# A change to a kernel

A Trainium2 kernel in Tile. Each change is traced through the code before it is run; then its result is given, and at the end why.

## The inputs

From the reference program:

~~~python
D_MODEL = 1024
BATCH = 1
SEQ = 256
DEPTH = 2
D_FF = 2816
FFN_RES_SCALE = 0.5
RMS_EPS = 1e-6
PLE_DIM = 256
QBLK = 128
A_HEADS = 8
A_KV_HEADS = 2
A_GROUP = A_HEADS // A_KV_HEADS
A_HEAD_DIM = 64
WINDOW = 128
B_HEADS = 8
B_Q_LORA = 256
B_KV_LORA = 128
B_NOPE_DIM = 64
B_ROPE_DIM = 32
B_V_DIM = 64
ROPE_THETA = 10000.0
C_HEADS = 16
C_HEAD_DIM = 64
FORGET_BIAS_CENTER = 3.0
N_EVEN = (DEPTH + 1) // 2
N_ODD = DEPTH // 2
EVEN_IN_SPLITS = (A_HEADS * A_HEAD_DIM, A_KV_HEADS * A_HEAD_DIM, A_KV_HEADS * A_HEAD_DIM, B_Q_LORA, B_KV_LORA, B_ROPE_DIM)
EVEN_IN_DIM = A_HEADS * A_HEAD_DIM + 2 * A_KV_HEADS * A_HEAD_DIM + B_Q_LORA + B_KV_LORA + B_ROPE_DIM
EVEN_MIX_DIM = A_HEADS * A_HEAD_DIM + B_HEADS * B_V_DIM
ODD_MIX_DIM = C_HEADS * C_HEAD_DIM
ODD_IN_DIM = 3 * ODD_MIX_DIM + C_HEADS
DEPTH_2 = 1
N_MEM = 256
EPS = 1e-6
NEG = -1e30
MOBA_HEADS = 8
MOBA_HD = 64
MOBA_WIDTH = MOBA_HEADS * MOBA_HD
MOBA_BLOCK = 256
MOBA_TOPK = 3
Q_CHUNK = 128
GMLP_GROUPS = 8
def setup_inputs(seed=0):
    out = dict(first_inputs(seed))
    for name, value in second_inputs(seed + 1).items():
        if name != "x":
            out[name + "_2"] = value
    return out
def setup_inputs(seed=0):
    import zlib
    import numpy as np
    out = dict(_drawn_inputs(seed))
    spreads = {}
    factors = {'ple_norm': 2.811,
     'ev_sinks': 3.7,
     'ev_cq_norm': 4.412,
     'ev_ckv_norm': 3.123,
     'norm_mix_g_2': 4.866,
     'gmlp_norm_g_2': 8.0,
     'norm_xa_g_2': 8.0,
     'norm_mem_g_2': 8.0,
     'norm_ffn_g_2': 30.88,
     'final_g_2': 31.968}
    for name, (base, spread) in spreads.items():
        noise = np.random.default_rng([zlib.crc32(name.encode()), seed]).standard_normal(out[name].shape)
        drawn = base * np.exp(spread * noise) if base else spread * noise
        out[name] = __import__('jax').numpy.asarray(drawn.astype(out[name].dtype))
    for name, factor in factors.items():
        out[name] = (out[name] * factor).astype(out[name].dtype)
    return out
~~~

## The kernel

This version passes the check below. Parts that the changes do not touch are left out, as marked.

~~~python
import numpy as np
import concourse.bass as bass
import concourse.tile as tile
from concourse import mybir
F = mybir.dt.float32
R = mybir.dt.float32r
I32 = mybir.dt.int32
U32 = mybir.dt.uint32
I16 = mybir.dt.int16
B16 = mybir.dt.bfloat16
H16 = mybir.dt.float16
AF = mybir.ActivationFunctionType
OP = mybir.AluOpType
AX = mybir.AxisListType
D = 1024
S = 256
FF = 2816
NCH = FF // 256
# ... lines 19 to 40 left out
def size(dt):
    return 2 if dt in (I16, B16, H16) else 4
class Buf:
    __slots__ = ("shape", "dt", "tag", "slot", "space", "real")
    def __init__(self, shape, dt, tag, slot, space):
        self.shape, self.dt, self.tag, self.slot, self.space, self.real = list(shape), dt, tag, slot, space, None
class View:
    __slots__ = ("buf", "ops", "rows", "at", "dtype")
    def __init__(self, buf, ops, rows, at, dtype):
        self.buf, self.ops, self.rows, self.at, self.dtype = buf, ops, rows, at, dtype
    @property
    def shape(self):
        return (self.rows, *self.at.shape)
    def then(self, name, a, k, at, rows=None, dtype=None):
        return View(self.buf, self.ops + ((name, a, k),), rows or self.rows, at, dtype or self.dtype)
    def __getitem__(self, i):
        i = i if isinstance(i, tuple) else (i,)
        return self.then("__getitem__", (i,), {}, self.at[i[1:]], len(range(self.rows)[i[0]]))
    def unsqueeze(self, i):
        return self.then("unsqueeze", (i,), {}, np.expand_dims(self.at, i - 1))
    def to_broadcast(self, shape):
        return self.then("to_broadcast", (list(shape),), {}, np.broadcast_to(self.at, shape[1:]))
    def bitcast(self, dt):
        a, old, new = self.at, size(self.dtype), size(dt)
        if new < old:
            a = np.stack([a, a + new], -1).reshape(*a.shape[:-1], -1)
        elif new > old:
            a = a[..., ::new // old]
        return self.then("bitcast", (dt,), {}, a, dtype=dt)
    def rearrange(self, pattern, **sizes):
        def parse(side):
            out, group = [], None
            for w in side.replace("(", " ( ").replace(")", " ) ").split():
                if w == "(":
                    group = []
                elif w == ")":
                    out, group = out + [group], None
                elif group is None:
                    out.append([w])
                else:
                    group.append(w)
            return out[1:]
        left, right = (parse(s) for s in pattern.split("->"))
        n = dict(sizes)
        for names, d in zip(left, self.at.shape):
            known = int(np.prod([n[x] for x in names if x in n]))
            for x in names:
                n.setdefault(x, d // known)
        flat = [x for g in left for x in g]
        a = self.at.reshape([n[x] for x in flat]).transpose([flat.index(x) for g in right for x in g])
        return self.then("rearrange", (pattern,), sizes, a.reshape([int(np.prod([n[x] for x in g])) for g in right]))
    def parts(self):
        return np.unique(self.at // 256).tolist()
    def get(self):
        x = self.buf.real
        for name, a, k in self.ops:
            x = getattr(x, name)(*a, **k)
        return x
class Dram(View):
    __slots__ = ()
    def then(self, name, a, k, *_):
        return Dram(self.buf, self.ops + ((name, a, k),), 1, self.at, self.dtype)
    def __getitem__(self, i):
        return self.then("__getitem__", (i,), {})
    def rearrange(self, pattern, **sizes):
        return self.then("rearrange", (pattern,), sizes)
class Ins:
    __slots__ = ("eng", "op", "a", "k", "outs", "reads", "group")
    def __init__(self, eng, op, a, k, outs, reads, group):
        self.eng, self.op, self.a, self.k, self.outs, self.reads, self.group = eng, op, a, k, outs, reads, group
    def emit(self, nc):
        real = {k: v.get() if isinstance(v, View) else v for k, v in self.k.items()}
        return getattr(getattr(nc, self.eng), self.op)(*[v.get() if isinstance(v, View) else v for v in self.a], **real)
class Recorder:
    def __init__(self):
        self.ins, self.group, self.count = [], 0, {}
    def __getattr__(self, engine):
        if engine.startswith("__"):
            raise AttributeError(engine)
        return Engine(self, engine)
    def tile(self, shape, dt, tag, bufs, space):
        k = self.count[tag] = self.count.get(tag, -1) + 1
        b = Buf(shape, dt, tag, k % bufs, space)
        if space == "dr":
            return Dram(b, (), 1, np.zeros(1, int), dt)
        at = (np.arange(int(np.prod(shape[1:]))) * size(dt)).reshape(shape[1:])
        return View(b, (), shape[0], at, dt)
class Engine:
    def __init__(self, rec, name):
        self.rec, self.name = rec, name
    def __getattr__(self, method):
        def call(*a, **k):
            outs = [k[x] for x in ("out", "accum_out") if x in k] + ([] if "out" in k else [a[0]])
            reads = [x for x in (*a, *k.values()) if isinstance(x, View) and not any(x is y for y in outs)]
# ... lines 135 to 140 stand in the diff
        self.fn, self.cost, self.blocks, self.deps, self.side = fn, cost, list(blocks), list(deps), side
        self.back = back
        self.piece, self.end = None, 1e9
def cut(x, w):
    return x.rearrange("p (a b) -> p a b", b=w)
def gap(cost):
    return Unit(None, cost)
def close(units):
    out, wait = [], 0.0
    for u in units:
        if u.fn is None:
            wait += u.cost
            continue
        if wait and out:
            u.deps.append((out[-1], wait))
        wait = 0.0
# ... lines 157 to 159 left out
        out.append(u)
    return out
class Body:
    def __init__(self, tc, ap):
        self.tc, self.nc, self.ap = tc, Recorder(), ap
        self.ev, self.od, self.xa, self.m2, self.pe, self.xu = {}, {}, {}, {}, {}, {}
    def sb(self, shape, dt, tag, bufs=1):
        return self.nc.tile(shape, dt, tag, bufs, "sb")
    def slot(self, tag, bufs, n, dt=F):
        return self.sb([128, n], dt, tag, bufs)
    def short(self, dt=F):
        return self.slot("s", 10, 512, dt)
    def ps(self, shape, tag):
        bufs = 2 if tag[0] == "a" else 1
        full = self.nc.tile([128, 512], F, tag, bufs, "ps")
# ... lines 175 to 178 left out
        elif len(shape) == 4:
            v = v.rearrange("p (a b c) -> p a b c", a=shape[1], b=shape[2])
        return v
    def defer(self, fn, wait=0.0):
        self.pending.append((self.end + wait, fn))
# ... lines 184 to 188 left out
    def lin(self, t, key, nk, cols, getx, tag, done, group=None):
# ... lines 190 to 192 left out
        for k0 in range(0, nk, per):
            ks = list(range(k0, min(nk, k0 + per)))
            def fn(wv, ks=ks):
                if ks[0] == 0:
                    st["ps"] = self.ps([128, w], tag)
# ... lines 198 to 200 left out
                if ks[-1] == nk - 1:
                    self.defer(lambda: done(st["ps"]))
            yield Unit(fn, 3 * w * len(ks) / 2380.0, [(key, k, tuple(cols)) for k in ks])
    def lin2(self, t, key, nk, getx, tags, done, last_split=True):
        st = {}
        n = nk - 2 if last_split else nk
        for k in range(n):
            def fn(wv, k=k):
# ... lines 209 to 213 left out
                if k == nk - 1:
                    self.defer(lambda: (done(0, st[0]), done(1, st[1])))
            yield Unit(fn, 1.28, [(key, k, ((0, 512),)), (key, k, ((512, 512),))])
        if not last_split:
            return
        for hf in range(2):
            def fn(wv, hf=hf):
                if nk == 2:
                    st[hf] = self.ps([128, 512], tags[hf])
                for i, k in enumerate((nk - 2, nk - 1)):
                    xh, xl = getx(k)
                    self.mm3(st[hf], xh, xl, wv[i][0], wv[i][1], k == 0, k == nk - 1)
                self.defer(lambda: done(hf, st[hf]))
            yield Unit(fn, 1.28, [(key, nk - 2, ((512 * hf, 512),)), (key, nk - 1, ((512 * hf, 512),))])
    def rsqrt(self, ss, n, out, g=None):
        g = g or self.nc.gpsimd
        w = self.sb([128, 4], F, "rsq", 3)
        g.tensor_scalar(w[:, 0:1], ss, 1.0 / n, EPS, op0=OP.mult, op1=OP.add)
        g.tensor_scalar(w[:, 2:3].bitcast(I32), w[:, 0:1].bitcast(I32), -0.5, float(0x5F3759DF),
                        op0=OP.mult, op1=OP.add)
        g.tensor_scalar(w[:, 1:2], w[:, 0:1], -0.5, None, op0=OP.mult)
        y = w[:, 2:3]
        for i in range(3):
            g.tensor_scalar(w[:, 3:4], y, y, w[:, 1:2], op0=OP.mult, op1=OP.mult)
            z = out if i == 2 else w[:, 2:3]
            g.tensor_scalar(z, w[:, 3:4], 1.5, y, op0=OP.add, op1=OP.mult)
    def rsqrt2(self, ss, ns, out):
# ... lines 241 to 243 left out
        for i in range(2):
            g.tensor_scalar(v[:, i:i + 1], ss[:, i:i + 1], 1.0 / ns[i], EPS, op0=OP.mult, op1=OP.add)
        g.tensor_scalar(out.bitcast(I32), v.bitcast(I32), -0.5, float(0x5F3759DF), op0=OP.mult, op1=OP.add)
        g.tensor_scalar(xh, v, -0.5, None, op0=OP.mult)
        for i in range(3):
            g.tensor_tensor(u, out, out, op=OP.mult)
            g.tensor_tensor(u, u, xh, op=OP.mult)
            g.tensor_scalar(u, u, 1.5, None, op0=OP.add)
            g.tensor_tensor(out, out, u, op=OP.mult)
    def split_T(self, src, n, dh, dl, tag, gain=None, scale=None):
        nc = self.nc
        tp = self.ps([128, n, 128], tag)
        for j in range(n):
            nc.tensor.transpose(tp[:, j, :], src[:, 128 * j:128 * j + 128], self.ident)
        if gain is None:
            if scale is None:
                nc.scalar.activation(dh, tp, AF.Copy)
                nc.vector.tensor_tensor(dl, tp, dh.bitcast(F), op=OP.subtract)
            else:
                nc.scalar.activation(dh, tp, AF.Copy, scale=scale)
                nc.vector.scalar_tensor_tensor(dl, tp, scale, dh.bitcast(F), op0=OP.mult, op1=OP.subtract)
        else:
            for j in range(n):
                nc.scalar.activation(dh[:, j, :], tp[:, j, :], AF.Copy, scale=gain[:, j:j + 1])
            for j in range(n):
                nc.vector.scalar_tensor_tensor(dl[:, j, :], tp[:, j, :], gain[:, j:j + 1],
                                               dh[:, j, :].bitcast(F), op0=OP.mult, op1=OP.subtract)
# ... lines 271 to 275 left out
    def sumsq(self, src, n, ss=None):
        ss = self.sb([128, 1], F, "ss", 4) if ss is None else ss
        self.nc.scalar.activation(self.slot("junk", 1, 512).bitcast(mybir.dt.bfloat16)[:, :n], src, AF.Square,
                                  accum_out=ss)
# ... lines 280 to 283 left out
    def norm(self, t, name, src=None, rname="rs", pre=PRE, post=POST, tags="pa", fn=None, half=False):
        gi = 0 if name == "fin" else GAINS.index(name) * 8
        def part(hf):
            def run(_):
                gains = self.gfin if name == "fin" else self.gcols
                s = self.h[t] if src is None else src(t)
# ... lines 290 to 293 left out
        def stats(_):
            ss = self.sumsq(self.h[t] if src is None else src(t), 1024)
            self.rs[t] = self.sb([128, 1], F, f"{rname}{t}", 2)
            self.rsqrt(ss, 1024, self.rs[t])
            if half:
                self.half_rs(t)
            if fn is not None and t == 0:
                self.prime(fn)
        if name in EARLY:
            yield Unit(part(0), 0.43, back=[(2, SOON[0]), (1, SOON[1])])
            yield Unit(part(1), 0.43, back=[(2, SOON[2])])
        else:
            yield gap(pre)
            yield Unit(part(0), 0.43)
            yield Unit(part(1), 0.43)
        yield Unit(stats, 0.0)
        yield gap(post)
    def ffn(self, t, key, normname):
        nc = self.nc
        yield from self.norm(t, normname, fn=None if key == "ffa0" else AF.Silu)
# ... lines 314 to 316 left out
        def gu(c):
            def done(ps):
                w = self.short()
                sg = w[:, :256]
                nc.scalar.activation(sg, ps[:, :256], AF.Silu, scale=self.rs[t])
                act[c] = w[:, 256:512]
                nc.vector.scalar_tensor_tensor(act[c], ps[:, 256:], self.rs[t], sg, op0=OP.mult, op1=OP.mult)
            return list(self.lin(t, key + "gu", 8, [(256 * c, 256), (FF + 256 * c, 256)], self.getx(t), f"m{t}", done))
# ... lines 325 to 328 left out
        def dn(c):
            last = c == NCH - 1
            for i in range(2):
                def fn(wv, i=i):
# ... lines 333 to 335 left out
                    for j in range(2):
                        k, hf = (j, i) if last else (i, j)
                        self.mm3(acc[hf], h[:, k, :], l[:, k, :], wv[j][0], wv[j][1],
                                 c == 0 and k == 0, last and k == 1)
                    if last:
                        hs = self.h[t][:, 512 * i:512 * i + 512]
                        nc.vector.scalar_tensor_tensor(hs, acc[i], 0.5, hs, op0=OP.mult, op1=OP.add)
                if last:
                    b = [(key + "dn", 2 * c + j, ((512 * i, 512),)) for j in range(2)]
                else:
                    b = [(key + "dn", 2 * c + i, ((512 * j, 512),)) for j in range(2)]
# ... lines 347 to 369 left out
    def ple(self, t, i):
        nc = self.nc
        pp = {}
        def load(_):
# ... lines 374 to 376 left out
            nc.scalar.activation(pp["H"], raw, AF.Copy)
            nc.vector.tensor_tensor(pp["L"], raw, pp["H"].bitcast(F), op=OP.subtract)
# ... lines 379 to 381 left out
        ns = list(self.norm(t, f"ple_norm{i}", tags="mp", half=True))
# ... lines 383 to 386 left out
        def gdone(hf):
            def done(ps):
                th = self.sb([128, 512], F, "rope", 2)
                nc.scalar.activation(th, ps, AF.Tanh, scale=self.hr[t])
                nc.vector.scalar_tensor_tensor(th, th, 1.0, pp[hf], op0=OP.add, op1=OP.mult)
                hs = self.h[t][:, 512 * hf:512 * hf + 512]
                nc.vector.scalar_tensor_tensor(hs, th, 0.5, hs, op0=OP.mult, op1=OP.add)
            return done
        for hf in range(2):
            yield from self.lin(t, f"pleg{i}", 8, [(512 * hf, 512)], self.getx(t), f"{'mp'[hf]}{t}", gdone(hf))
    def attn(self, t, nh, nk, qk, v, hd, out, scale, mask, sink=None, cq=None, tags=("p", "m")):
# ... lines 398 to 403 left out
        def scores(g):
            def fn(_):
# ... lines 406 to 408 left out
                for b in range(0, 4, hb):
                    ps = self.ps([128, hb, K], f"a{t}")
                    for j in range(hb):
                        q, ks = qk(4 * g + b + j)
                        for c, kk in enumerate(ks):
                            nc.tensor.matmul(ps[:, j, 128 * c:128 * c + 128], q, kk, start=True, stop=True)
                    for j in range(b, b + hb):
                        m, o, i = mask(4 * g + j), s[j // hb][:, j % hb, :], ps[:, j - b, :]
                        if m is None:
                            m = self.mask[:, :128].unsqueeze(1).to_broadcast([128, nk, 128])
                            o, i = cut(o, 128), cut(i, 128)
                        nc.vector.tensor_tensor_reduce(
                            out=o, in0=i, in1=m, op0=OP.add, op1=OP.max, scale=scale, scalar=-3e38,
                            accum_out=mx[:, j:j + 1])
                    k = slice(b, b + hb)
                    if sink is not None:
                        nc.vector.tensor_tensor(mx[:, k], mx[:, k], sink(g)[:, k], op=OP.max)
                    if cq is not None:
                        nc.vector.tensor_tensor(sm[:, 3, k], mx[:, k], cq(g)[:, k], op=OP.add)
                        nc.vector.tensor_tensor(neg[:, k], cq(g)[:, k], sm[:, 3, k], op=OP.subtract)
                    else:
                        nc.vector.tensor_scalar(neg[:, k], mx[:, k], -1.0, None, op0=OP.mult)
                if sink is not None:
                    nc.gpsimd.tensor_tensor(sm[:, 3], sink(g), mx, op=OP.subtract)
                st[g] = (s, sm)
            return Unit(fn, 0.86 * nk)
        def exps(g, b):
            def fn(_):
                s, sm = st[g]
                neg, den = sm[:, 1], sm[:, 2]
                for j in range(b, b + hb):
                    e = s[j // hb][:, j % hb, :]
                    nc.scalar.activation(e, e, AF.Exp, bias=neg[:, j:j + 1], accum_out=den[:, j:j + 1])
                if sink is not None and b + hb == 4:
                    nc.scalar.activation(sm[:, 4], sm[:, 3], AF.Exp)
                    nc.gpsimd.tensor_tensor(den, den, sm[:, 4], op=OP.add)
# ... lines 445 to 453 left out
        def trans(g):
            def fn(_):
                s, _ = st[g]
                pT = []
                for i, b in enumerate(range(0, 4, hb)):
                    tp = self.ps([128, hb, nk, 128], f"{tags[i % len(tags)]}{t}")
                    for j in range(hb):
                        for c in range(nk):
                            nc.tensor.transpose(tp[:, j, c, :], s[i][:, j, 128 * c:128 * c + 128], self.ident)
                    p = self.sb([128, 512], F, "pTs", 4).rearrange("p (a b c) -> p a b c", a=hb, b=nk)
# ... lines 464 to 485 left out
        S, W, T, P = ([f(g) for g in range(ng)] for f in (scores, weights, trans, pv))
        E = [[exps(g, b) for b in range(0, 4, hb)] for g in range(ng)]
# ... lines 488 to 511 left out
        sb = cs[:, 1].unsqueeze(1).to_broadcast([128, nh, half])
# ... lines 513 to 517 left out
    def heads_T(self, src, w, n, dst, tag):
        nc = self.nc
        tp = self.ps([128, n, 128], tag)
# ... lines 521 to 523 left out
    def residual(self, t):
        def done(hf, ps):
# ... lines 526 to 528 left out
    def even(self, t):
        nc = self.nc
        yield from self.norm(t, "mix_norm0")
        V = self.ev.setdefault(t, {})
# ... lines 533 to 584 left out
        a = list(self.attn(
            t, 8, t + 1, aqk, lambda h: [self.ev[c]["av"][:, 64 * (h // 4):64 * (h // 4) + 64] for c in range(t + 1)],
            64, self.outT(t), 0.125,
            mask=lambda h: self.alibi[:, h, 128 * (1 - t):], sink=lambda g: self.sinks[:, 4 * g:4 * g + 4],
# ... lines 589 to 621 left out
        _, _, W0, T0, P0, W1, T1, P1 = a
# ... lines 623 to 628 left out
    def sb_later(self, V, key, shape, tag, bufs):
        def get():
            if key not in V:
                V[key] = self.sb(shape, F, tag, bufs)
            return V[key]
        return get
    def odd(self, t):
        nc = self.nc
        yield from self.norm(t, "mix_norm1")
        V = self.od.setdefault(t, {})
# ... lines 639 to 648 left out
        def cat(nm, hf, w):
            def done(ps):
# ... lines 651 to 657 left out
        def vdone(hf):
            def done(ps):
# ... lines 660 to 684 left out
        def outs(c, n):
# ... lines 686 to 704 left out
        kT, qT = ([catT(nm, g) for g in range(4)] for nm in "kq")
# ... lines 706 to 714 left out
    def memkv(self, t):
        nc = self.nc
        V = self.xa.setdefault(t, {})
# ... lines 718 to 728 left out
        def half(hf):
# ... lines 730 to 766 left out
    def mix2(self, t):
        nc = self.nc
        V = self.m2.setdefault(t, {})
# ... lines 770 to 772 left out
        def qk(nm):
            def done(ps):
# ... lines 775 to 794 left out
        def gelu(nm):
            def done(ps):
# ... lines 797 to 807 left out
        def outs(c, n):
# ... lines 809 to 830 left out
        def gate(nm, hf):
            def done(ps):
# ... lines 833 to 848 left out
        order = [a[0], 1, a[1], 1, a[2], 1, a[3], 2, a[4], 1, a[5], 1, a[6], 2, a[7], 3, [Unit(sgu, 0.86)], 3,
# ... lines 850 to 857 left out
        def branch(nm):
            def done(hf, ps):
# ... lines 860 to 886 left out
    def cross(self, t, mk, kT, mv):
        nc = self.nc
        V = self.xa[t]
# ... lines 890 to 901 left out
        def qT(_):
# ... lines 903 to 910 left out
        if t == 1:
            for u in (self.xu[0][0], a[0][0]):
                u.deps.append((kT, 0.6))
            for u in (self.xu[0][1], a[3][0]):
                u.deps.append((mv[-1], 0.8))
# ... lines 916 to 948 left out
    def weights(self, units):
        self.pieces = []
        cur = 0
        for u in units[0]:
# ... lines 953 to 956 left out
            if not self.pieces or cur + w > PIECE:
                self.pieces.append([])
# ... lines 959 to 970 left out
        self.items = []
        for j in range(128 + DAHEAD):
            if j >= DAHEAD:
                self.items.append(("U", j - DAHEAD))
            if j < 128:
                self.items.append(("D", j))
        n = len(self.pieces)
        self.slots = [p % NHL for p in range(n)] + [m % NP for m in range(len(self.items))]
        last = {}
        self.prev = []
        for p, sl in enumerate(self.slots):
            self.prev.append(last.get(sl, -1))
            last[sl] = p
    def pack(self, get):
        out = np.empty(self.offs[-1], np.float32)
        for p, off, n in zip(self.pieces, self.offs, self.widths):
            v = out[off:off + 128 * n].reshape(128, n)
            c = 0
            for key, k, cols in p:
                for c0, w in cols:
                    v[:, c:c + w] = get(key)[128 * k:128 * k + 128, c0:c0 + w]
                    c += w
        return out
    def load_piece(self, p):
# ... lines 995 to 998 left out
        else:
            w = PIECE
            kind, j = self.items[p - n]
            src = self.ap["wdn"][j] if kind == "D" else self.ap["wup"][:, j, :]
        raw = self.sb([128, PIECE], F, "raw", NRAW)[:, :w]
        self.nc.sync.dma_start(raw, src)
        self.raw[p] = raw
    def split(self, p):
        nc = self.nc
        while self.next_load < len(self.slots) and self.next_load < p + NRAW:
# ... lines 1009 to 1013 left out
        nc.scalar.activation(h, src, AF.Copy)
        d = w - self.share
        nc.vector.tensor_tensor(l[:, :d], src[:, :d], h[:, :d].bitcast(F), op=OP.subtract)
        if self.share:
            nc.gpsimd.tensor_tensor(l[:, d:], src[:, d:], h[:, d:].bitcast(F), op=OP.subtract)
        self.hl[p] = (h, l)
    def prefetch(self, upto, oldest):
        while self.next_split < len(self.slots) and self.next_split <= upto and self.prev[self.next_split] < oldest:
            self.split(self.next_split)
            self.next_split += 1
    def run_units(self, units):
        pos = [0, 0]
        pe, split = 0.0, 0.0
        ready = {}
        need = []
        for t in range(2):
            n, last = [0] * (len(units[t]) + 1), len(self.pieces)
            n[-1] = last
            for i in range(len(units[t]) - 1, -1, -1):
                if units[t][i].piece is not None:
                    last = units[t][i].piece[0]
                n[i] = last
            need.append(n)
        def oldest():
            return min(need[0][pos[0]], need[1][pos[1]])
        def prefetch(upto):
# ... lines 1040 to 1042 left out
            for p in range(n, self.next_split):
                split = max(split, pe) + SPLIT[0]
                ready[p] = split + SPLIT[1]
        def start(t):
# ... lines 1047 to 1050 left out
            if u.piece is not None:
# ... lines 1052 to 1054 left out
                r = max(r, ready[p] if p in ready else max(pe, split) + SPLIT[2])
            return r
        self.pending = []
        def flush(now):
            due = sorted((x for x in self.pending if x[0] <= now + 0.01), key=lambda x: x[0])
            self.pending = [x for x in self.pending if x[0] > now + 0.01]
            for x in due:
                x[1]()
        def sides(t):
            while pos[t] < len(units[t]) and units[t][pos[t]].side:
                u = units[t][pos[t]]
                u.end = max(d.end + w for d, w in u.deps)
                self.pending.append((u.end, lambda f=u.fn: f(None)))
                pos[t] += 1
        while pos[0] < len(units[0]) or pos[1] < len(units[1]):
# ... lines 1070 to 1077 left out
            if u.piece is not None:
# ... lines 1079 to 1081 left out
                for b in u.blocks:
                    w = sum(x[1] for x in b[2])
                    wv.append((h[:, c:c + w], l[:, c:c + w]))
# ... lines 1085 to 1095 left out
    def peer_q(self, t):
        nc = self.nc
        V = self.pe.setdefault(t, {})
# ... lines 1099 to 1110 left out
        def qdone(c):
            def done(ps):
                V["q", c] = cut(self.slot("qT", 4, 512), 128)
                nc.scalar.activation(V["q", c], cut(ps, 128), AF.Copy, scale=self.rs[t])
            return done
        def qT(c):
            def fn(_):
                V["qT", c] = cut(self.slot("pTs", 4, 512), 128)
                self.heads_T(V.pop(("q", c)), 128, 4, V["qT", c], f"{'m' if c == 3 else 'p'}{t}")
            return Unit(fn, 0.4)
        def best(c):
            def fn(_):
                if c == 0:
                    w = self.slot("C1", 2, 1040)
# ... lines 1125 to 1129 left out
                q = V.pop(("qT", c))
                for j in range(4):
                    nc.tensor.matmul(ps[:, j, :], q[:, j, :], self.subT[:, 4 * c + j, :], start=True, stop=True)
                nc.scalar.activation(V["s"][:, 4 * c:4 * c + 4], ps, AF.Copy)
# ... lines 1134 to 1136 left out
        for c in range(4):
            us = list(self.lin(t, "peer_q", 8, [(512 * c, 512)], self.getx(t), f"m{t}", qdone(c)))
            yield us[0]
            if c > 0:
                yield qT(c - 1)
# ... lines 1142 to 1152 left out
        yield qT(3)
# ... lines 1154 to 1161 left out
    def top16(self, srcs, n, v, iu):
        nc = self.nc
        mr = cut(self.slot("junk", 1, 512), 128)[:, :, :n]
        for j, x in enumerate(srcs):
            nc.vector.max(v[:, j, :8], x)
        for j, x in enumerate(srcs):
            nc.vector.match_replace(out=mr[:, j], in_to_replace=v[:, j, :8], in_values=x, imm_value=-3e38)
        for j, x in enumerate(srcs):
            nc.vector.max_index(iu[:, j, :8], v[:, j, :8], x)
        for j, x in enumerate(srcs):
            nc.vector.max(v[:, j, 8:], mr[:, j])
        for j, x in enumerate(srcs):
            nc.vector.max_index(iu[:, j, 8:], v[:, j, 8:], mr[:, j])
    def peer_sel(self, t):
        nc = self.nc
        V = self.pe[t]
        def cand(_):
            w = self.slot("C2", 2, 1040)
# ... lines 1180 to 1186 left out
            for a in range(8):
                n = PAIRS[a]
                for eng, d, x in ((nc.vector, V["c"], v), (nc.gpsimd, V["e"], f)):
                    eng.tensor_tensor(d[:, :, o:o + n], x[:, :, 1, :n],
                                      x[:, :, 0, a:a + 1].to_broadcast([128, 8, n]), op=OP.add)
                o += n
            for eng, d, x in ((nc.vector, V["c"], v), (nc.gpsimd, V["e"], f)):
                eng.tensor_tensor(d[:, :, o:], x[:, :, 0, 8:], x[:, :, 1, 0:1].to_broadcast([128, 8, 8]), op=OP.add)
            w = self.slot("V", 2, 1024)
            names = ["tv", "tp", "tf", "ex", "es", "ei", "i1"]
            for i, nm in enumerate(names):
                V[nm] = w[:, 128 * i:128 * i + 128]
            V["sum"], V["rec"] = w[:, 896:904], w[:, 904:912]
        def top(hs):
            def fn(_):
                self.top16([V["c"][:, h, :] for h in hs], NC, cut(V["tv"], 16)[:, hs[0]:hs[-1] + 1],
                           cut(V["tp"], 16).bitcast(U32)[:, hs[0]:hs[-1] + 1])
            return fn
        def exps(_):
            tv, ex = cut(V["tv"], 16), cut(V["ex"], 16)
            nc.vector.tensor_copy(V["tf"], V["tp"].bitcast(U32))
            nc.vector.tensor_tensor(ex, tv, tv[:, :, 0:1].to_broadcast([128, 8, 16]), op=OP.subtract)
            nc.scalar.activation(V["ex"], V["ex"], AF.Exp)
        def soft(_):
            ex = cut(V["ex"], 16)
            nc.vector.reduce_sum(V["sum"], ex, axis=AX.X)
            nc.vector.reciprocal(V["rec"], V["sum"])
            nc.vector.tensor_tensor(ex, ex, V["rec"].unsqueeze(2).to_broadcast([128, 8, 16]), op=OP.mult)
        def dec(h):
            def fn(_):
                eq = cut(self.slot("E", 2, 1024)[:, :16 * NC], NC)
                nc.vector.tensor_tensor(eq, self.iota[:, :NC].unsqueeze(1).to_broadcast([128, 16, NC]),
                                        cut(V["tf"], 16)[:, h, :].unsqueeze(2).to_broadcast([128, 16, NC]),
                                        op=OP.is_equal)
                nc.gpsimd.tensor_tensor(eq, eq, V["e"][:, h, :].unsqueeze(1).to_broadcast([128, 16, NC]), op=OP.mult)
                V["eq", h] = eq
            return fn
        def red(h):
            def fn(_):
                nc.vector.reduce_sum(cut(V["es"], 16)[:, h, :], V.pop(("eq", h)), axis=AX.X)
            return fn
        def fin(_):
            ei, i1 = V["ei"].bitcast(I32), V["i1"].bitcast(I32)
            nc.vector.tensor_copy(ei, V["es"])
            nc.vector.tensor_scalar(i1, ei, 7, None, op0=OP.logical_shift_right)
            nc.vector.tensor_scalar(ei, ei, 127, None, op0=OP.bitwise_and)
# ... lines 1233 to 1253 stand in the diff
        us.append(Unit(cand, (1.3, 2.6, 0)))
        us += [Unit(top(list(range(i, i + 4))), (2.45, 0, 0)) for i in range(0, 8, 4)]
        us.append(Unit(exps, (0.35, 0, 2.8)))
        for h in range(8):
            us.append(Unit(dec(h), (0.9, 1.9, 0)))
            if h > 0:
                us.append(Unit(red(h - 1), (0.9, 0, 0)))
            if h == 2:
                us.append(Unit(soft, (0.5, 0, 0)))
        us += [Unit(red(7), (0.9, 0, 0)), Unit(fin, (0.8, 0, 0))]
        return us, Unit(finT, (0.6, 0, 0.5), deps=[(us[-1], 3.0)])
# ... lines 1265 to 1285 stand in the diff
                X, Y = W.pop(("X", q)), W.pop(("Y", q))
# ... lines 1287 to 1293 stand in the diff
                nc.scalar.activation(W["st"][:, :, o:o + 4].rearrange("p i t -> p t i"), ps, AF.Copy)
                if q % 4 == 3:
                    nc.scalar.dma_start(self.coef[q // 4], W["st"])
            return fn
        Hs, Ps = [], []
        for q in range(64):
            d = [(ready[q // 32], 0.0)] + ([(Ps[q - 4], -9.0)] if q >= 4 else [])
            Hs.append(Unit(hot(q), (1.54, 0, 0), deps=d))
            Ps.append(Unit(prod(q), (0, 0, 0.52), deps=[(Hs[q], 1.5)]))
        Ps[4].deps.append((picked, -9.0))
        return Hs, Ps
    def load_coef(self, b):
        x = self.slot("KT", 2, 2048).rearrange("p (g i t) -> p g i t", g=16, i=8)
        self.nc.sync.dma_start(x, self.coef[:, :, 8 * b:8 * b + 8, :].rearrange("g p i t -> p g i t"))
        self.cb[b] = x
    def prep(self, j):
        nc = self.nc
        if j % 8 == 0:
            if j == 0 and 0 not in self.cb:
                self.load_coef(0)
            if j + 8 < 128:
                self.load_coef(j // 8 + 1)
        ca = self.slot("qT", 4, 512)[:, :256]
        nc.gpsimd.tensor_tensor(cut(ca, 16), cut(self.act.pop(j), 16), self.cb[j // 8][:, :, j % 8, :],
                                op=OP.mult)
        w = self.slot("pTs", 4, 512, R)
        h, l = w[:, :256], w[:, 256:]
        nc.scalar.activation(h, ca, AF.Copy)
        nc.vector.tensor_tensor(l, ca, h.bitcast(F), op=OP.subtract)
        self.ca[j] = h, l
    def experts(self):
        nc = self.nc
        n0 = len(self.pieces)
# ... lines 1327 to 1334 stand in the diff
        s1[0].deps.append((f0, -9.0))
        s1.append(f1)
        mixed = []
        for i, u in enumerate(Hs[:32]):
            mixed += [u] + s1[len(s1) * i // 32:len(s1) * (i + 1) // 32]
        bg = [Ps, s0 + [f0], mixed + Hs[32:]]
        free = [0.0] * 3
        def background(now):
            moved = True
            while moved:
                moved = False
                for us in bg:
                    if not us:
                        continue
                    u = us[0]
                    ready = max([now] + [d.end + w for d, w in u.deps])
                    if ready > now or any(c and x > now + SLACK for c, x in zip(u.cost, free)):
                        continue
                    for e, c in enumerate(u.cost):
                        if c:
                            free[e] = max(free[e], now) + c * BG[e]
                    u.end = max(x for x, c in zip(free, u.cost) if c)
                    us.pop(0).fn(None)
                    moved = True
        for m, (kind, j) in enumerate(self.items):
            self.share = SHARE if any(bg) else 0
            if m == DAHEAD - 1:
                now = 1e6
                while any(bg):
                    now += 20.0
                    background(now)
                for i in range(2):
                    self.prep(i)
            if kind == "U":
# ... lines 1369 to 1372 left out
                if j == 100:
                    self.fin_g = self.slot("E", 2, 1024)
# ... lines 1375 to 1416 left out
            if kind == "D" and j % 2 == 1:
                nc.scalar.activation(cut(pair, 256), ps, AF.Gelu_apprx_tanh)
            if any(bg):
                background(2.6 * (m + 1))
                filled = m
            elif 0 not in self.cb and m >= filled + 3:
                self.load_coef(0)
    def finish(self, t, hf, y):
        nc = self.nc
        if hf == 0:
            self.fin[t] = self.slot("ao", 2, 1024), self.sb([128, 2], F, "ss2", 2), self.sb([128, 1], F, "rf", 2)
        w, ss, _ = self.fin[t]
        c = slice(512 * hf, 512 * hf + 512)
        h = self.h[t][:, c]
        nc.vector.tensor_tensor(h, y[t, hf], h, op=OP.add)
# ... lines 1432 to 1435 left out
    def finish_r(self, t, eng):
        w, ss, r = self.fin[t]
        eng.tensor_tensor(ss[:, 0:1], ss[:, 0:1], ss[:, 1:2], op=OP.add)
        self.rsqrt(ss[:, 0:1], 1024, r, eng)
    def finish_out(self, t):
        nc = self.nc
        w, _, r = self.fin[t]
        for hf in range(2):
# ... lines 1444 to 1446 left out
            else:
                nc.scalar.activation(w[:, c], w[:, c], AF.Copy, scale=r)
            nc.sync.dma_start(self.ap["out"][128 * t:128 * t + 128, c], w[:, c])
    def constants(self):
        nc, ap = self.nc, self.ap
        def load(name, shape, src=None, bufs=1):
            x = self.sb(shape, F, "c_" + name, bufs)
            nc.sync.dma_start(x, ap[name] if src is None else src)
# ... lines 1455 to 1460 left out
        self.prime(AF.Silu)
# ... lines 1462 to 1474 left out
    def late_constants(self):
        load, bc, ap = self.load, self.bc, self.ap
        self.mask = load("mask", [128, 256])
# ... lines 1478 to 1487 left out
        self.iota = load("iota", [128, 128])
# ... lines 1489 to 1505 left out
    def build(self, units, experts=True):
        tc, nc, rec = self.tc, self.tc.nc, self.nc
        self.xH, self.xL, self.rs, self.hr, self.pp = {}, {}, {}, {}, {}
        self.raw, self.hl, self.next_load, self.next_split = {}, {}, 0, 0
        self.coef = rec.tile([16, 128, 128, 16], F, "coef", 1, "dr")
        self.constants()
        self.run_units(units)
        if experts:
            self.experts()
        with tc.tile_pool(name="sb", bufs=1) as sb, \
                tc.tile_pool(name="ps", bufs=1, space=bass.MemoryType.PSUM) as ps, \
                tc.tile_pool(name="dr", bufs=1, space=bass.MemoryType.DRAM) as dr, tc.manual_schedule():
            pools = {"sb": sb, "ps": ps, "dr": dr}
            for i in self.order(rec.ins):
                for v in i.outs + i.reads:
                    b = v.buf
                    if b.real is None:
                        b.real = pools[b.space].tile(b.shape, b.dt, name=b.tag, **(
# ... lines 1524 to 1530 stand in the diff
    q = np.arange(128)[:, None]
    kj = np.arange(256)[None, :]
    dist = q + 128 - kj
    c["mask"] = np.where(dist >= 0, 0.0, NEG).astype(np.float32)
    slopes = 2.0 ** (-8.0 * np.arange(1, 9) / 8)
    band = (dist >= 0) & (dist < 128)
    c["alibi"] = np.where(band[:, None, :], -8.0 * slopes[None, :, None] * dist[:, None, :], NEG).astype(np.float32)
    def cs(half, inv):
        ang = (np.arange(S, dtype=np.float32)[:, None] * inv[None, :].astype(np.float32)).astype(np.float32)
        return np.stack([np.cos(ang), np.sin(ang)], 1).astype(np.float32).reshape(2, 128, 2, half)
    c["csB"] = cs(16, 10000.0 ** (-np.arange(0, 32, 2) / 32.0))
    c["csM"] = cs(32, 10000.0 ** (-np.arange(32) / 32.0))
    c["iota"] = np.broadcast_to(np.arange(128, dtype=np.float32), (128, 128)).copy()
    c["triu"] = np.triu(np.ones((128, 128), np.float32))
    return c
def layouts(i):
# ... lines 1547 to 1592 left out
def kernel(**inputs):
# ... lines 1594 to 1597 left out
    with tile.TileContext(nc) as tc:
# ... lines 1599 to 1602 left out
        arrays["ws"] = body.pack(lambda key: w[key])
        arrays = {f"in_{n}_dram": np.ascontiguousarray(a) for n, a in arrays.items()}
        for n, a in arrays.items():
# ... lines 1606 to 1610 left out
~~~

## The check

Each version is built for the chip and then run in the instruction-level simulator with its race detector on. The run must end, and the outputs must be finite and agree with the reference within bounds. A version can fail by a data race, a semaphore race, a deadlock, NaN or inf, wrong values, a read of memory that it has not written, or a refusal by the build. The simulator fills memory that was never written with NaN and refuses most reads of bytes that still belong to an earlier tile. Tile gives a tile its slot at its first write; tiles of one tag take their slots in the order in which the code first writes them, while other ready work may be reordered; a deadlock over slots is found when the kernel is built.

## Change 1, to the kernel above

~~~diff
--- before.py
+++ after.py
@@ -135,6 +135,150 @@
             self.rec.ins.append(Ins(self.name, method, a, k, [x for x in outs if isinstance(x, View)], reads,
                                     self.rec.group))
         return call
+QUEUES = ("tensor", "vector", "scalar", "gpsimd", "sync")
+AFTER = {("tensor", "scalar"): 37, ("tensor", "vector"): 37, ("tensor", "gpsimd"): 80, ("tensor", "sync"): 27,
+         ("vector", "tensor"): 54, ("vector", "scalar"): 34, ("vector", "gpsimd"): 79, ("vector", "sync"): 27,
+         ("scalar", "tensor"): 52, ("scalar", "vector"): 33, ("scalar", "gpsimd"): 78, ("scalar", "sync"): 27,
+         ("gpsimd", "tensor"): 53, ("gpsimd", "vector"): 34, ("gpsimd", "scalar"): 33, ("gpsimd", "sync"): 27,
+         ("tensor", "tensor"): -1000, ("vector", "vector"): 35, ("scalar", "scalar"): 30, ("gpsimd", "gpsimd"): 100}
+LAND, WIRE = 2100, 220
+TABLE = 1283
+RUN = 6
+def columns(v):
+    return v.at.size
+def times(i):
+    views = i.outs + i.reads
+    n = max(columns(v) for v in views)
+    small = min(size(v.dtype) for v in views) == 2
+    ps = any(v.buf.space == "ps" for v in i.reads)
+    if i.op == "dma_start":
+        return 330, LAND
+    if i.eng == "tensor":
+        n = columns(i.outs[0])
+        if i.op == "transpose":
+            return 109, 272
+        if i.a[1].dtype == F:
+            return (223, 388) if n > 64 else (200, 380)
+        if n < 256:
+            return 112, 290
+        return 0.4427 * n + 5.8, 0.43 * n + 172
+    if i.eng == "vector":
+        if i.op in ("max", "max_index", "match_replace"):
+            b = n + 60
+        elif i.op in ("tensor_scalar", "tensor_copy") and not ps:
+            b = 0.54 * n + 120 if n > 4 else 80
+        elif small:
+            b = 0.53 * n + 65
+        elif n <= 32:
+            b = n + 80
+        else:
+            b = 1.04 * n + (80 if i.op == "tensor_tensor_reduce" or not ps else 110)
+        return b, b + (85 if n > 4 else 90)
+    if i.eng == "scalar":
+        b = 0.833 * n + (190 if "accum_out" in i.k else 100)
+        return b, b + (10 if "accum_out" in i.k else 105)
+    b = 2.3 * n + 250
+    return b, b
+def table(i, now):
+    f = i.a[2]
+    if f in (AF.Silu, AF.Gelu_apprx_tanh, AF.Exp, AF.Ln):
+        return {AF.Silu: "silu", AF.Gelu_apprx_tanh: "gelu", AF.Exp: "exp", AF.Ln: "ln"}[f]
+    return now
+class Plan:
+    def __init__(self, ins):
+        self.ins = ins
+        self.depend()
+        self.times = [times(i) for i in ins]
+    def depend(self):
+        writer, readers, users, last, former = {}, {}, {}, {}, {}
+        self.before = []
+        for n, i in enumerate(self.ins):
+            d = set()
+            for v in i.outs + i.reads:
+                b = v.buf
+                if b not in users:
+                    users[b] = []
+                    former[b] = users.get(last.get((b.tag, b.slot)), ())
+                    last[b.tag, b.slot] = b
+            for v in i.outs:
+                d.update(former[v.buf])
+            for v, write in [(v, False) for v in i.reads] + [(v, True) for v in i.outs]:
+                for p in v.parts():
+                    key = v.buf, p
+                    d.add(writer.get(key, n))
+                    if write:
+                        d.update(readers.get(key, ()))
+            for v in i.reads:
+                for p in v.parts():
+                    readers.setdefault((v.buf, p), []).append(n)
+            for v in i.outs:
+                for p in v.parts():
+                    writer[v.buf, p], readers[v.buf, p] = n, []
+            for v in i.outs + i.reads:
+                users[v.buf].append(n)
+            self.before.append(d - {n})
+    def runs(self):
+        out, last = [], -2
+        for n, i in enumerate(self.ins):
+            if (i.eng == "tensor" and last == n - 1 and len(out[-1]) < RUN
+                    and self.ins[last].outs[0].buf is i.outs[0].buf):
+                out[-1].append(n)
+            else:
+                out.append([n])
+            last = n if i.eng == "tensor" else last
+        return out
+    def order(self):
+        ins, runs = self.ins, self.runs()
+        of = {x: c for c, r in enumerate(runs) for x in r}
+        before = [set(of[y] for x in r for y in self.before[x]) - {c} for c, r in enumerate(runs)]
+        queue = None
+        for c, r in enumerate(runs):
+            if ins[r[0]].eng == "sync":
+                before[c] |= {queue} if queue is not None else set()
+                queue = c
+        after = [[] for _ in runs]
+        for c, b in enumerate(before):
+            for x in b:
+                after[x].append(c)
+        left = [len(b) for b in before]
+        usable = [0.0] * len(ins)
+        free = dict.fromkeys(QUEUES, 0.0)
+        waiting = {e: [] for e in QUEUES}
+        now, wire = "silu", 0.0
+        def ready(x):
+            e = ins[x].eng
+            return max([usable[y] + (AFTER[ins[y].eng, e] if ins[y].op != "dma_start" else 0)
+                        for y in self.before[x]], default=0.0)
+        def release(c):
+            waiting[ins[runs[c][0]].eng].append((ready(runs[c][0]), c))
+        for c, n in enumerate(left):
+            if not n:
+                release(c)
+        out = []
+        while len(out) < len(ins):
+            t, e = min((max(free[e], min(w)[0]), e) for e, w in waiting.items() if w)
+            c = min(c for r, c in waiting[e] if r <= t)
+            waiting[e] = [w for w in waiting[e] if w[1] != c]
+            for x in runs[c]:
+                i = ins[x]
+                busy, done = self.times[x]
+                s = max(free[e], ready(x))
+                if i.op == "dma_start":
+                    part = [v for v in i.outs + i.reads if v.buf.space != "dr"][0]
+                    wire = max(wire, s + LAND - 1500) + columns(part) * 512 / WIRE
+                    usable[x] = max(wire, s + LAND)
+                else:
+                    if e == "scalar":
+                        was, now = now, table(i, now)
+                        s += TABLE if was != now else 0
+                    usable[x] = s + done
+                free[e] = s + busy
+                out.append(x)
+            for d in after[c]:
+                left[d] -= 1
+                if not left[d]:
+                    release(d)
+        return [ins[x] for x in out]
 class Unit:
     __slots__ = ("blocks", "cost", "fn", "piece", "deps", "end", "side", "back")
     def __init__(self, fn, cost, blocks=(), deps=(), side=False, back=()):
@@ -1233,21 +1377,25 @@
             nc.vector.tensor_copy(V["tf"], i1)
             nc.vector.tensor_copy(V["es"], ei)
             w = self.slot("rope", 2, 512)
-            V["idx"] = cut(w[:, :128].bitcast(B16), 128)
-            V["pow"], V["m"] = w[:, 128:192].bitcast(B16), cut(w[:, 192:320].bitcast(H16), 128)
-            V["w"] = w[:, 320:448]
+            V["idx"] = w[:, :256].bitcast(B16).rearrange("p (q s i d) -> p q s i d", s=2, i=4, d=2)
+            V["m"] = w[:, 256:].bitcast(H16).rearrange("p (k t d) -> p k t d", k=2, d=2)
+            V["pow"], V["w"] = cut(V["tp"].bitcast(B16), 2), V["tv"]
         def finT(_):
             ps = self.ps([128, 3, 128], f"p{t}")
             for j, nm in enumerate(("tf", "es", "ex")):
                 nc.tensor.transpose(ps[:, j, :], V[nm], self.ident)
-            nc.scalar.activation(V["idx"], ps[:, :2, :], AF.Copy)
+            for j in range(2):
+                nc.scalar.activation(V["idx"][:, :, j], cut(ps[:, j, :], 4).unsqueeze(3).to_broadcast([128, 32, 4, 2]),
+                                     AF.Copy)
             nc.scalar.activation(V["w"], ps[:, 2, :], AF.Copy)
             bits = V["w"].bitcast(U32)
-            nc.vector.tensor_scalar(V["pow"].bitcast(I16), cut(V["w"].bitcast(I16), 2)[:, :, 1], 0x7F80, None,
+            nc.vector.tensor_scalar(V["pow"].bitcast(I16),
+                                    cut(V["w"].bitcast(I16), 2)[:, :, 1:2].to_broadcast([128, 128, 2]), 0x7F80, None,
                                     op0=OP.bitwise_and)
             nc.vector.tensor_scalar(bits, bits, 0x7FFFFF, 0x3F800000, op0=OP.bitwise_and, op1=OP.bitwise_or)
-            nc.vector.tensor_copy(V["m"][:, 0], V["w"])
-            nc.vector.tensor_tensor(V["m"][:, 1], V["w"], V["m"][:, 0], op=OP.subtract)
+            wide = V["w"].unsqueeze(2).to_broadcast([128, 128, 2])
+            nc.vector.tensor_copy(V["m"][:, 0], wide)
+            nc.vector.tensor_tensor(V["m"][:, 1], wide, V["m"][:, 0], op=OP.subtract)
         us = []
         for c in range(2, 4):
             us += [Unit(self.pick(t, c, i).fn, (2.05, 0, 0)) for i in range(2)]
@@ -1265,21 +1413,24 @@
     def peer_coef(self, ready, picked):
         nc = self.nc
         W = {}
-        iota = cut(self.mask.bitcast(B16), 4)
-        nc.gpsimd.tensor_copy(iota, self.iota.unsqueeze(2).to_broadcast([128, 128, 4]))
+        iota = cut(self.mask.bitcast(B16)[:, :128], 2)
+        nc.gpsimd.tensor_copy(iota, cut(self.iota, 2))
+        wide = [128, 8, 64, 2]
         def hot(q):
             def fn(_):
                 V = self.pe[q // 32]
                 c = slice(4 * q % 128, 4 * q % 128 + 4)
-                X = W["X", q] = self.slot("pTs", 4, 512).bitcast(B16).rearrange("p (s e i) -> p s e i", s=2, i=4)
-                Y = W["Y", q] = self.slot("qT", 4, 512).bitcast(H16).rearrange("p (s e i) -> p s e i", s=2, i=4)
-                nc.vector.tensor_tensor(X, iota.unsqueeze(1).to_broadcast([128, 2, 128, 4]),
-                                        V["idx"][:, :, c].unsqueeze(2).to_broadcast([128, 2, 128, 4]),
-                                        op=OP.is_equal)
-                nc.vector.tensor_tensor(Y, X[:, 1].unsqueeze(1).to_broadcast([128, 2, 128, 4]),
-                                        V["m"][:, :, c].unsqueeze(2).to_broadcast([128, 2, 128, 4]), op=OP.mult)
-                nc.vector.tensor_tensor(X[:, 0], X[:, 0], V["pow"][:, c].unsqueeze(1).to_broadcast([128, 128, 4]),
-                                        op=OP.mult)
+                X = W["X", q] = cut(self.slot("pTs", 4, 512).bitcast(B16), 128)
+                Y = W["Y", q] = self.slot("qT", 4, 512).bitcast(H16).rearrange("p (k i e) -> p k i e", k=2, i=4)
+                x = X.rearrange("p a (b d) -> p a b d", d=2)
+                nc.vector.tensor_tensor(x, iota.unsqueeze(1).to_broadcast(wide),
+                                        V["idx"][:, q % 32].rearrange("p s i d -> p (s i) d").unsqueeze(2)
+                                        .to_broadcast(wide), op=OP.is_equal)
+                half = [128, 4, 64, 2]
+                for k in range(2):
+                    nc.vector.tensor_tensor(Y[:, k].rearrange("p i (b d) -> p i b d", d=2), x[:, 4:],
+                                            V["m"][:, k, c].unsqueeze(2).to_broadcast(half), op=OP.mult)
+                nc.vector.tensor_tensor(x[:, :4], x[:, :4], V["pow"][:, c].unsqueeze(2).to_broadcast(half), op=OP.mult)
             return fn
         def prod(q):
             def fn(_):
@@ -1287,7 +1438,7 @@
                 ps = self.ps([128, 4, 128], f"p{q % 2}")
                 for i in range(4):
                     for k in range(2):
-                        nc.tensor.matmul(ps[:, i, :], X[:, 0, :, i], Y[:, k, :, i], start=k == 0, stop=k == 1)
+                        nc.tensor.matmul(ps[:, i, :], X[:, i, :], Y[:, k, i, :], start=k == 0, stop=k == 1)
                 if q % 4 == 0:
                     W["st"] = cut(self.slot("KT", 2, 2048), 16)
                 o = 4 * (q % 4)
@@ -1327,8 +1478,8 @@
         self.act, self.cb, self.ca, self.fin = {}, {}, {}, {}
         y, held = {}, {}
         ring = [(f"w{x}{i}", 1, 1024) for i in range(NP, NHL) for x in "HL"] + [("s", 10, 512)] * 10 + [("stage", 1, 2048)] \
-            + [("ao", 2, 1024)] * 2 + [("E", 2, 1024)] * 2 + [("V", 2, 1024)] * 2 + [("C1", 2, 1040)] * 2 \
-            + [("C2", 2, 1040)] * 2
+            + [("ao", 2, 1024)] * 2 + [("E", 2, 1024)] * 2 + [("C1", 2, 1040)] * 2 + [("C2", 2, 1040)] * 2 \
+            + [("V", 2, 1024)] * 2
         room, nring = [], 0
         (s0, f0), (s1, f1) = self.peer_sel(0), self.peer_sel(1)
         Hs, Ps = self.peer_coef((f0, f1), s1[3])
@@ -1524,7 +1675,7 @@
                             {} if b.space == "dr" else {"tag": f"{b.tag}.{b.slot}", "bufs": 1}))
                 i.emit(nc)
     def order(self, ins):
-        return ins
+        return Plan(ins).order()
 def consts():
     c = {}
     c["ident"] = np.eye(128, dtype=np.float32)
~~~

### Trace

1. The hunks, in the diff's order.
   - `QUEUES` through `Plan`: a host-side list scheduler over recorded `Ins`, using tag/slot reuse, 256-byte parts, runs of PE instructions and the sync order.
   - `fin`/`finT`: the "rope" tile becomes `idx` (q,s,i,d) and `m` (k,t,d); `pow` moves into the "V" tile's `tp`, `w` into its `tv`.
   - `peer_coef`: `iota` shrinks to 128 bf16; `X` becomes [128,8,128], `Y` [128,2,4,128]; three multiplies replace two.
   - `prod`: matmul operands follow the new layout.
   - `ring`: the two "V" entries move behind C1 and C2.
   - `order`: returns `Plan(ins).order()`.

2. Are all conflicts between instructions edges? `outs` holds `out`, `accum_out` or `a[0]`; `reads` holds every other View. A read adds `writer.get(key, n)`; a write adds the last writer and all `readers` of each part. With `activation(e, e, ...)` the read is the same object and drops out of `reads`, but the write still waits for the previous writer. Parts are whole 256-byte blocks, so partial overlap is covered conservatively. For `prod`, `ps` parts give the matmul to activation edge. For `self.coef`, `at` is one zero, so every store and load shares part 0 and the loads follow all the stores. Closed by `writer[v.buf, p], readers[v.buf, p] = n, []`.

3. Can a slot be refilled early? For pTs (4 slots), `X` of q=0 has, say, slot s and q=4 has slot s again. `former[b] = users.get(last.get((b.tag, b.slot)), ())` keeps the old buffer's users, and `d.update(former[v.buf])` puts each write of the new buffer after them, the PE reads included. Reads of the new buffer follow its writer. Emission creates tiles under `f"{b.tag}.{b.slot}"` with `bufs` 1, so a new tile of one slot appears only after the old one's last user is emitted. No early overwrite follows.

4. Can the scheduler stall or the queues cross? A run is made only of consecutive recorded PE instructions (`last == n - 1`), so nothing outside lies between its members and collapsing it makes no cycle. All edges point from lower to higher record index, and the sync chain does too. `left[d]` reaches zero only after every predecessor is out. The emission is therefore topological, and each engine's queue is a subsequence of it, including scalar's coef DMAs. `t >= min(w)[0]`, so the `min` that selects `c` is never empty. No deadlock arises here.

5. Lookups in the cost code: the printed engine names are tensor, vector, scalar, gpsimd and sync. `AFTER` has every compute-to-queue pair, and a DMA source adds 0. `i.a[2]` in `table` exists for the printed `activation(out, in, func)` calls. `prime` is left out. A DMA's `part` needs a non-"dr" View: raw, consts, `W["st"]` and `w` supply one. These numbers affect only order.

6. Does reordering break PSUM accumulation? The Trainium skill's PSUM page says a `first_mm` clears the bits of the whole bank in the quadrants written, so another group's start inside an open group makes the open group overwrite. `Plan` knows 256-byte parts, not banks. In `prod` the sequence is i=0: k0,k1; i=1; i=2; then i=3. `RUN = 6` cuts at (i=0..2) and (i=3): no pair is split, and a run is emitted whole. So `prod` is safe even if the second run goes first. `lin`, `lin2` and `dn` write one region per bank, so their matmuls chain through the same parts. Scores use `start=True, stop=True`.

7. One printed place may carry two groups in a bank: `activation(cut(pair, 256), ps, AF.Gelu_apprx_tanh)` at odd j reads a `ps` filled by two D items. Each would have more matmuls than one run, and their columns share no parts. If the odd item's first run were issued between two runs of the even item, the even sum would be damaged. The issuing matmuls are left out (1375 to 1416). In the scheduler the odd run has a higher index, and `c = min(c for r, c in waiting[e] if r <= t)` prefers the even run whenever it is ready; its predecessor term is `-1000`, so only a late weight split can hold it. The splits come in the same record order, the odd item's later, and a `U` item may lie between. Slipping needs a late gpsimd part of `l`. This remains possible, not shown.

8. `finT` shapes. `w[:, :256].bitcast(B16)` has 512 elements = 32·2·4·2. `idx[:, :, j]` is (32,4,2). The source `cut(ps[:, j, :], 4)` is (32,4), unsqueezed and broadcast to (32,4,2); token 4q+i lands at (q,i). `m` has 512 = 2·128·2. ScalarE reads fp32 PSUM and writes bf16 SBUF, which is legal. Indices up to 127 are exact in bf16.

9. `pow` is `tp` as 256 bf16, (128,2); the source `[:, :, 1:2]` selects the high half and broadcasts. Is `tp` or `tv` still wanted? Their last printed readers are `exps` (`V["tf"]` copy, `ex` subtract), before `fin`. `tv` occupies bytes 0 to 511 and `tp` 512 to 1023, disjoint. The pow read of `w` precedes the in-place `bits` write, and shared parts keep that order. `m` follows the normalised `w`.

10. `hot` at q=0, q=33 and q=63. `V = self.pe[q // 32]` gives 0, 1, 1; `idx[:, q % 32]` gives rows 0, 1, 31; `c` starts at 0, 4, 124. `(s i) d` has strides that merge, giving (8,2), then (8,1,2) to (8,64,2). `iota` is (64,2) from 128 values, so (b,d) names value 2b+d. x rows 0..3 are s=0, multiplied by `pow`; rows 4..7 are s=1, multiplied by `m`. The old code paired them the same way. Each operand has partition plus three free dims, which fits the 3-D tensor_tensor patterns of the Trainium skill's page on DVE operands.

11. `prod` reads `X[:, i, :]` as [128,128] and `Y[:, k, i, :]` as [128,128]. Both are written in full: x by `is_equal` over 8·64·2 = 1024, Y by k=0 and k=1 of 512 each. The output is the same [expert, expert] product for token 4q+i.

12. `ring` and lifetimes. `V["pow"]` and `V["w"]` now live in the V tile; hot reads `pow` until q=63, so V must not be handed out before then. The ring puts V last, and at `m == DAHEAD - 1` the loop `while any(bg)` drains every hot. C1 and C2 move forward by two entries; C2's `c` and `e` end with `dec(7)` of t=1. The lines that take entries from the ring and the constants are left out, so exact dates cannot be formed. The printed order puts the longest-lived tile last, consistent with the new lifetime.

13. Remaining: the mask tile is overwritten by `iota` after `run_units`; any earlier mask read that overlaps the overwritten bytes is a recorded reader of the same part, so the gpsimd copy waits. SBUF use does not grow.

14. Weighing. No certain fault follows. The residual risks are two hidden ones: interleaved groups of a shared bank (wrong values) and ring timing of V. The riskiest new access is the slot reuse under reordered emission, closed by `d.update(former[v.buf])`. The forecast is a pass with moderate doubt.

Verdict before the run: it passes the check (chance of passing: 71 in 100).

### Result

The version passed the check.

## Why change 1 passed

A near version deadlocked:

~~~text
DeadlockException: Deadlock detected!
Tile junk_11527 (needed by I-11528, InstMatchReplace from kernel.py::113) is waiting for a slot of tag 'junk.0' of pool 'sb' (bufs=1); all of that tag's slots are held by junk_11523.
Tile raw_11547 (needed by I-11548, InstDMACopy from kernel.py::113) is waiting for a slot of tag 'raw.1' of pool 'sb' (bufs=1); all of that tag's slots are held by raw_11405.
If the tiles on a line above must be live at the same time, raise bufs= for their tag or give some of them another tag.
  line 1747, in kernel: with tile.TileContext(nc) as tc:
~~~

From that version to this one:

~~~diff
--- before.py
+++ after.py
@@ -191,5 +191,5 @@
         self.times = [times(i) for i in ins]
     def depend(self):
-        writer, readers, users, last = {}, {}, {}, {}
+        writer, readers, users, last, former = {}, {}, {}, {}, {}
         self.before = []
         for n, i in enumerate(self.ins):
@@ -199,6 +199,8 @@
                 if b not in users:
                     users[b] = []
-                    d.update(users.get(last.get((b.tag, b.slot)), ()))
+                    former[b] = users.get(last.get((b.tag, b.slot)), ())
                     last[b.tag, b.slot] = b
+            for v in i.outs:
+                d.update(former[v.buf])
             for v, write in [(v, False) for v in i.reads] + [(v, True) for v in i.outs]:
                 for p in v.parts():
~~~

It could most easily have broken at the slot reuse that the new `order` reorders. A tile takes its slot at its first write, and each recorded slot is a tag with `bufs` 1. So it is safe to emit every instruction that could be a new tile's first write after all users of the slot's previous tile; one emitted ahead of an old user on its own engine can deadlock.

In `top16` the tile `mr`, from the one-slot tag "junk", is written by several `match_replace` calls. Each writes its own `mr[:, j]`, rows 512 bytes apart, so in different 256-byte parts. These writes have no edge between them, and any of them may become the first.

The near version added the old tile's users only inside `if b not in users`, that is, to the first recorded toucher. A later write, such as j = 1, could be emitted while old users were still to come. The message fits: an InstMatchReplace needing `junk_11527` waits for 'junk.0', held by `junk_11523`. It does not say which j. The raw.1 line is likely a consequence.

Here `former[b]` keeps the old users, and `for v in i.outs: d.update(former[v.buf])` gives the edge to every write. The rule comes from the check's slot text and the message.

On a chip. No chip run of this version is shown, and a pass in the simulator leaves that open.

The trace in hindsight. The forecast was right. Step 3 decided it: "puts each write of the new buffer after them" is exactly the property the near version lacked, and `d.update(former[v.buf])` is the right line. Step 3 used pTs; the `junk` rows in `top16` are where the near version broke.

Step 6 on `lin`, `lin2` and `dn`, all of step 7 and the ring timing in step 12 rest partly on left-out lines. The pass settles those doubts for the schedule that was built, in the simulator only: no PSUM group was damaged beyond the bounds and no ring tile was taken too early. The possible shared-bank fault of step 7 is not shown in the passing version.

To carry over. When a change reorders recorded instructions over reused tile slots, check that every write that may become a new tile's first, not only the first recorded one, waits for all users of the slot's previous tile. Look for tiles filled by several independent writes, such as `mr[:, j]`.
